# A change to a kernel

A Trainium2 kernel in raw Bass. Each change is traced through the code before it is run; then its result is given, and at the end why.

## The inputs

From the reference program:

~~~python
D_MODEL = 1024
BATCH = 1
SEQ = 256
DEPTH = 2
CHUNK = 64
EPS = 1e-6
N_A = DEPTH // 2
N_B = DEPTH - N_A
A_CHUNK = 128
A_DFF = 2 * D_MODEL
A_GROUPS = 8
A_GROUP_DIM = A_DFF // A_GROUPS
B_HEADS = 16
B_HEAD_DIM = D_MODEL // B_HEADS
N_LEFT_CHUNKS = 8
BAND = (N_LEFT_CHUNKS + 1) * CHUNK
MAX_REL = 256
ATTN_SCALE = B_HEAD_DIM ** -0.5
NEG_INF = -1e30
FFN_HIDDEN = -(-8 * D_MODEL // (3 * 256)) * 256
DEPTH_2 = 1
MEM_LEN = 256
HEAD_DIM = 64
NSA_HEADS = 8
NSA_KV_HEADS = 2
NSA_GROUP = NSA_HEADS // NSA_KV_HEADS
SB_HEADS = 8
MIX_WIDTH = (NSA_HEADS + SB_HEADS) * HEAD_DIM
CMP_LEN = 32
CMP_STRIDE = 16
CMP_HIDDEN = 256
SEL_BLOCK = 64
SEL_TOPK = 16
WINDOW = 512
Q_BLOCK = 128
ROT_DIM = HEAD_DIM // 4
ROPE_THETA = 500000.0
MEM_HEADS = 4
D_FF = 2816
NORM_EPS = 1e-6
NEG = -1e30
FORCE_SCORE = 1e4
KV_W = NSA_KV_HEADS * HEAD_DIM
IN_COLS = sum(IN_SPLITS)
_drawn_inputs = setup_inputs
def setup_inputs(seed=0):
    out = dict(first_inputs(seed))
    for name, value in second_inputs(seed + 1).items():
        if name != "x":
            out[name + "_2"] = value
    return out
def setup_inputs(seed=0):
    import zlib
    import numpy as np
    out = dict(_drawn_inputs(seed))
    spreads = {}
    factors = {'a_sgu_norm': 5.47,
     'kv_norm': 8.0,
     'b_norm': 8.0,
     'b_rel_bias': 5.303,
     'ffn_norm': 2.988,
     'nsa_q_norm_2': 8.0,
     'nsa_kc_norm_2': 8.0,
     'nsa_ks_norm_2': 8.0,
     'nsa_kw_norm_2': 8.0,
     'cmp_pos_k_2': 8.0,
     'cmp_pos_v_2': 3.128,
     'mem_x_norm_2': 8.0,
     'mem_kv_norm_2': 8.0,
     'mem_q_norm_2': 8.0,
     'mem_k_norm_2': 8.0,
     'ffn2_norm_2': 3.257}
    for name, (base, spread) in spreads.items():
        noise = np.random.default_rng([zlib.crc32(name.encode()), seed]).standard_normal(out[name].shape)
        drawn = base * np.exp(spread * noise) if base else spread * noise
        out[name] = __import__('jax').numpy.asarray(drawn.astype(out[name].dtype))
    for name, factor in factors.items():
        out[name] = (out[name] * factor).astype(out[name].dtype)
    return out
~~~

## The kernel

This version passes the check below. Parts that the changes do not touch are left out, as marked.

~~~python
from contextlib import ExitStack
import numpy as np
import concourse.bass as bass
from concourse import mybir
P = 128
F32 = mybir.dt.float32
F32R = mybir.dt.float32r
I32 = mybir.dt.int32
ALU = mybir.AluOpType
ACT = mybir.ActivationFunctionType
AX_X = mybir.AxisListType.X
TOK = 256
TT = TOK // P
D = 1024
KD = D // P
HEAD = 64
# ... lines 17 to 25 left out
B_HEADS = 16
# ... lines 27 to 36 left out
BLK = 512
# ... lines 38 to 57 left out
def build(nc, ins, out):
# ... lines 59 to 138 left out
    def banks(k):
        n_at[0] += k
        return n_at[0] - k
    def splits(k):
        m_at[0] += k
        return banks(k), m_at[0] - k
# ... lines 145 to 154 left out
        return dict(norm=tr, c=c, tr=t, cd=blocks(2), mem=between)
# ... lines 156 to 162 left out
    def banks_list(n):
        return list(range(banks(n), n_at[0]))
    def freed(n):
        before = len([x for x in ACT_FREED if x < n])
        return (s_afree, before + 1) if n in ACT_FREED else (s_tfree, n + 1 - before)
# ... lines 168 to 176 left out
    N_MIX = banks(16)
    M_MIX = m_at[0]
    m_at[0] += 8
    C_WOUT = blocks(2)
    F = [ffn_numbers()]
    T_KV = tile_splits()
    T_Q = tile_splits()
# ... lines 184 to 203 stand in the diff
    F.append(ffn_numbers())
    T_MIX2 = tile_splits()
    C_MIN = blocks(4)
    N_CSEL = banks(1)
    N_SB = [banks(4)]
    N_HEADS = banks(3)
    N_SB.append(banks(4))
    ACT_FREED = [n + h for n in N_SB for h in range(4)]
    C_MKV = blocks(1)
    STEPS2 = [(0, 0, (0, 1, 2, 3)), (0, 1, (0, 1, 2, 3))] + [(1, w, js) for w in range(2) for js in ((0, 1), (2, 3))]
    K_SW = 12
    N_S2, N_P2, T_ON = [], [], []
    N_S2.append(banks(2))
    N_S2.append(banks(2))
    N_P2.append(banks(2))
    N_CHT = banks(1)
    N_S2.append(banks(2))
    N_P2.append(banks(2))
    N_CKV = banks(2)
    N_S2.append(banks(2))
# ... lines 224 to 228 left out
    N_CP = banks(1)
    N_S2.append(banks(2))
    N_P2.append(banks(2))
    N_CO = banks(2)
    T_ON.append(splits(1))
    N_P2.append(banks(2))
    N_MKT = banks(1)
    T_ON.append(splits(1))
    C_MO = blocks(2)
    K_MATT = 24
    T_MX, N_MQT, N_S3, N_P3, T_MEMO = [splits(2), splits(2)], [], [], [], []
    N_MQT.append(banks(1))
    N_S3.append(banks(2))
    N_P3.append(banks(2))
    N_MQT.append(banks(1))
    N_S3.append(banks(2))
    T_MEMO.append(splits(1))
    N_P3.append(banks(2))
    T_FFN3 = [splits(2)]
    T_MEMO.append(splits(1))
# ... lines 249 to 255 stand in the diff
        def sem(name):
            return ctx.enter_context(nc.semaphore(name))
        acc = [ctx.enter_context(nc.psum_tensor(f"acc{i}", [P, BLK], F32)) for i in range(4)]
        tb = [ctx.enter_context(nc.psum_tensor(f"turn{i}", [P, BLK], F32)) for i in range(4)]
        raw = sb("raw", [P, RAW, UNIT])
# ... lines 261 to 274 left out
        xn = sb("xn", [P, TT, D])
# ... lines 276 to 279 left out
        after = sb("after", [P, P])
# ... lines 281 to 301 left out
        with ExitStack() as s:
# ... lines 303 to 305 left out
            val = sb("val", [P, TT, D], where=s)
            sc1 = sb("sc1", [P, 2, 2, BLK], where=s)
            pt1 = sb("pt1", [P, 2, BLK], where=s)
            mx1 = sb("mx1", [P, 12, 4], where=s)
            nm1 = sb("nm1", [P, 12, 4], where=s)
            sum1 = sb("sum1", [P, TT, B_HEADS], where=s)
            rs1 = sb("rs1", [P, TT, B_HEADS], where=s)
# ... lines 313 to 347 left out
                cmp_hl = [sb(f"cmp_{x}", [P, 2, 16, 32], F32R, where=s2) for x in ("high", "low")]
# ... lines 349 to 386 left out
        s_turned = sem("bank_filled")
        s_thi = sem("turned_high")
        s_tfree = sem("bank_read")
# ... lines 390 to 394 left out
        s_spr = sem("spatial_scaled")
        s_prod = sem("mixed_ready")
        s_max = sem("score_max")
        s_exp = sem("exp_done")
# ... lines 399 to 404 stand in the diff
        s_mixl = sem("mixer_loads")
        s_meml = sem("memory_loaded")
        s_ang = sem("angles_reduced")
        s_trig = sem("trig_done")
# ... lines 409 to 420 left out
        s_afree = sem("stick_weights")
# ... lines 422 to 441 left out
        def xt_rows(buf, hl, t, q):
            return xt[buf][:, hl, 4 * q:4 * q + 4, t * P:(t + 1) * P]
# ... lines 444 to 448 left out
        def spread(ap, dims):
            return bass.AP(ap.tensor, ap.offset, [list(ap.ap[0])] + dims)
# ... lines 451 to 483 left out
        def _(pool):
            chain = [0]
            def link(i):
                chain[0] += 1
                i.then_inc(s_pch, 1)
                pool.wait_ge(s_pch, chain[0])
# ... lines 490 to 514 left out
            def rsqrt_of(dst, src, n, width, ready, value, done):
                pool.wait_ge(ready, value)
# ... lines 517 to 565 left out
            pool.wait_ge(s_read, F[0]["cd"] + 2)
            table = ins["b_rel_bias"]
            pool.dma_start(rel[:], bass.AP(table.tensor, 2 * TOK + 1 - 384, [[1, P], [2 * TOK + 1, B_HEADS], [1, TOK]])
                           ).then_inc(s_stage, 16)
            pool.wait_ge(s_stage, 16)
            nc.gpsimd.memset(rel[0:HEAD, :, 0:HEAD], NEG).then_inc(s_rel, 1)
            pool.wait_ge(s_rel, 1)
            load_gain(G_FFN1)
            row_rsqrts(2)
            load_gain(G_MEMKV)
            pool.wait_ge(s_tfree, F[1]["norm"][1][0] + 2)
            pool.dma_start(xn[:], ins["mem_2"][0].rearrange("(t p) d -> p t d", p=P)).then_inc(s_meml, 16)
            for i, name in enumerate(("mem_q_norm_2", "mem_k_norm_2")):
                pool.dma_start(mgain[:, i], across(ins[name], HEAD)).then_inc(s_meml, 16)
            row_rsqrts(2)
            load_gain(G_FINAL)
            load_gain(G_FFN2)
            row_rsqrts(4)
            load_gain(G_MIX)
# ... lines 585 to 587 left out
            for i, v in enumerate(THETA ** (-np.arange(0, ROT, 2, dtype=np.float32) / np.float32(ROT))):
                link(nc.gpsimd.memset(freq[:, i:i + 1], float(np.float32(v))))
            link(nc.gpsimd.memset(posi[:], 0))
            for i, name in enumerate(("nsa_q_norm_2", "nsa_ks_norm_2", "nsa_kw_norm_2", "nsa_kc_norm_2")):
                pool.dma_start(gain12[:, i, :], across(ins[name], HEAD)).then_inc(s_mixl, 16)
            for i, x in enumerate("kv"):
# ... lines 594 to 607 left out
        def _(act):
            done = [0]
            def split_to(n):
                for u in range(done[0], min(n, N_UNITS)):
# ... lines 612 to 615 left out
                    nc.scalar.activation(w_hi[:, u % RING, 0:kt * w], raw[:, u % RAW, 0:kt * w],
                                         ACT.Copy).then_inc(s_hi, 1)
                done[0] = max(done[0], n)
            def squares(r, t, src, ready, value, plain=None):
                act.wait_ge(ready, value)
# ... lines 621 to 625 left out
            def high(n, dst):
                act.wait_ge(s_turned, n + 1)
                src = tb[n % 4][:]
                if len(dst.shape) == 3:
                    src = src.rearrange("p (k n) -> p k n", k=dst.shape[1])
                nc.scalar.activation(dst, src, ACT.Copy).then_inc(s_thi, 1)
# ... lines 632 to 643 left out
            def ffn(f):
                u0, c0, tr = U_FFN[f][0], F[f]["c"], F[f]["tr"]
                for b in range(FFN_NB):
# ... lines 647 to 649 left out
                    if b == 0:
                        act.wait_ge(s_rstd, RSQRTS.index((R_FFN[f], 1)) + 1)
# ... lines 652 to 665 left out
            def high_half(u, i):
                half = slice(i * UNIT // 2, (i + 1) * UNIT // 2)
                nc.scalar.activation(w_hi[:, u, half], raw[:, u % RAW, half], ACT.Copy).then_inc((s_phi, s_hi)[i], 1)
# ... lines 669 to 701 left out
            norm_stage(R_FFN0, 0, C_WOUT, F[0]["norm"], U_WOUT + 8)
            ffn(0)
            norm_stage(R_KV, 1, F[0]["cd"], T_KV, U_V)
            def read_values(b):
                act.wait_ge(s_used, U_V + 2 * b + 2)
                for t in range(TT):
                    last = nc.scalar.activation(val[:, t, b * BLK:(b + 1) * BLK], acc[2 * ((C_V + b) % 2) + t][:],
                                                ACT.Copy)
                last.then_inc(s_read, 1)
            def read_kq(i):
                act.wait_ge(s_used, U_KQ + i + 1)
                dst = (kt_, qt)[i % 2][:, 2 * (i // 2):2 * (i // 2) + 2, :].rearrange("p k n -> p (k n)")
                nc.scalar.activation(dst, acc[2 - 2 * (i % 2)][:], ACT.Copy).then_inc(s_kq, 1)
            def exps(i):
                g, t, js = STEPS1[i]
                nk = keys_of(t)
                for half in range(2):
                    act.wait_ge(s_max, 2 * i + half + 1)
                    for e, j in enumerate(js):
                        seg = sc1[:, i % 2, half, e * nk:(e + 1) * nk]
# ... lines 722 to 729 stand in the diff
                high_rows(T_Q, 1, t)
            split_to(U_KQ + 2)
            read_values(1)
            split_to(U_KQ + 4)
            read_kq(0)
# ... lines 735 to 739 left out
            split_to(U_KQ + 7)
            read_kq(3)
            split_to(U_KQ + 8)
            exps(1)
            read_kq(4)
# ... lines 745 to 753 stand in the diff
            read_kq(7)
# ... lines 755 to 760 stand in the diff
            high_rows(F[1]["norm"], 0, 0)
            split_to(U_O + 6)
            squares(R_FFN1, 0, X, s_row, 3, squares_out[:])
            split_to(U_O + 8)
            high_rows(F[1]["norm"], 0, 1)
# ... lines 766 to 772 left out
            high_rows(F[2]["norm"], 0, 0)
# ... lines 774 to 776 left out
            high_rows(F[2]["norm"], 0, 1)
# ... lines 778 to 785 left out
            def read_sqk(b, i):
                act.wait_ge(s_used, U_SQK[b] + i + 1)
                dst = (sqt, skt)[i][:, 2 * b:2 * b + 2, :].rearrange("p k n -> p (k n)")
                nc.scalar.activation(dst, acc[2 * i][:], ACT.Copy).then_inc(s_kq, 1)
            def stick_logs(b):
                if b:
                    act.wait_ge(s_sbpv, b)
                for h in range(4):
                    n = N_SB[b] + h
                    act.wait_ge(s_turned, n + 1)
                    nc.scalar.activation(stick[:, h, :], tb[n % 4][:, 0:384], ACT.Softplus, scale=SCALE).then_inc(s_sp, 1)
            def stick_weights(b):
                for h in range(4):
                    act.wait_ge(s_tri, 4 * b + h + 1)
                    nc.scalar.activation(stick[:, h, :], tb[(N_SB[b] + h) % 4][:, 0:384], ACT.Exp,
                                         scale=SCALE).then_inc(s_afree, 1)
            def stick_high(b):
                act.wait_ge(s_used, U_SQK[1] + 2)
                act.wait_ge(s_sbpv, b + 1)
                nc.scalar.activation(pair(xt_hl(0), 0, 4 + 2 * b), acc[(3, 1)[b]][:], ACT.Copy).then_inc(s_sbhi, 1)
            def exps2(i):
                t, w, js = STEPS2[i]
                nk = keys_of(t)
                for g in range(2):
# ... lines 810 to 815 left out
                    last.then_inc(s_afree, 1)
            def exps3(t):
                for half in range(2):
# ... lines 819 to 825 left out
                    last.then_inc(s_afree, 1)
            def high_memo(t):
                n = T_MEMO[t][0]
                act.wait_ge(s_turned, n + 1)
                nc.scalar.activation(xt[0][:, 0, 0:2, t * P:(t + 1) * P],
                                     tb[n % 4][:, 0:256].rearrange("p (k n) -> p k n", k=2), ACT.Copy).then_inc(s_thi, 1)
            split_to(U_MIN + 6)
            act.wait_ge(s_built, 3)
            nc.scalar.activation(ident_r[:], ident[:], ACT.Copy).then_inc(s_masks, 1)
            nc.scalar.activation(unseen_r[:], unseen[:], ACT.Copy).then_inc(s_masks, 1)
            nc.scalar.activation(ahead_r[:], ahead[:], ACT.Copy).then_inc(s_masks, 1)
# ... lines 837 to 850 left out
            nc.scalar.activation(cmp_hl[0][:], cmp_g, ACT.Copy).then_inc(s_chi, 1)
# ... lines 852 to 910 left out
        def _(dve):
# ... lines 912 to 914 left out
            def link(i):
                chain[0] += 1
                i.then_inc(s_dch, 1)
                dve.wait_ge(s_dch, chain[0])
            def split_to(n):
                for u in range(done[0], min(n, N_UNITS)):
                    kt, w, _ = units[u]
                    dve.wait_ge(s_hi, u + 1)
                    V.tensor_tensor(w_lo[:, u % RING, 0:kt * w], raw[:, u % RAW, 0:kt * w],
                                    w_hi[:, u % RING, 0:kt * w].bitcast(F32), ALU.subtract).then_inc(s_lo, 1)
                done[0] = max(done[0], n)
            def low(n, m, dst, hi):
                dve.wait_ge(s_thi, m + 1)
                src = tb[n % 4][:]
                if len(dst.shape) == 3:
                    src = src.rearrange("p (k n) -> p k n", k=dst.shape[1])
                V.tensor_tensor(dst, src, hi.bitcast(F32), ALU.subtract).then_inc(s_tfree, 1)
# ... lines 932 to 936 left out
            def scaled(src, r, g, t, dst=None, done=None):
                dve.wait_ge(s_rstd, RSQRTS.index((r, t)) + 1)
# ... lines 939 to 942 left out
            def gained(g, t, ready, value):
                dve.wait_ge(ready, value)
                dve.wait_ge(s_gain[g % 2], 16 * (g // 2 + g % 2))
                V.tensor_tensor(xn[:, t, :], X[:, t, :], gain_rows[:, g % 2, :], ALU.mult).then_inc(s_xn, 1)
# ... lines 947 to 1000 left out
            def copy_bank(n, dst, cols=BLK):
                dve.wait_ge(s_turned, n + 1)
                V.tensor_copy(dst, tb[n % 4][:, 0:cols]).then_inc(s_tfree, 1)
            def first_gained(t):
                dve.wait_ge(s_x[t], 16)
                for i in range(2):
                    dve.wait_ge(s_gainp, i + 1)
                    half = slice(i * BLK, (i + 1) * BLK)
                    V.tensor_tensor(xn[:, t, half], X[:, t, half], acc[2 * i + 1][:], ALU.mult).then_inc((s_xh, s_xn)[i], 1)
# ... lines 1010 to 1024 left out
            def mix_steps(b):
                for pos in MIX_AT.get(b, ()):
                    what, gp, i = MIX_ORDER[pos]
                    n = N_MIX + pos
                    if what == "mix":
                        dve.wait_ge(s_turned, n + 1)
                        V.tensor_tensor(mixed[:], tb[n % 4][:], sgu_gain[:, gp * BLK:(gp + 1) * BLK],
                                        ALU.mult).then_inc(s_tfree, 1)
                        dve.wait_ge(s_tfree, n + 1)
# ... lines 1034 to 1060 left out
            norm_stage(0, C_WOUT, U_WOUT + 7, None, R_FFN0, G_FFN0, F[0]["norm"])
# ... lines 1062 to 1065 left out
            def rel_bias(t, half, js, nk):
                first = rel[:, 2 * js[0] + half, 0:nk]
                return bass.AP(first.tensor, first.offset + nk - 1, [list(first.ap[0]), [2 * TOK, len(js)], [-1, nk]])
            def shift(i):
                g, t, js = STEPS1[i]
                nk, nh = keys_of(t), len(js)
                for half in range(2):
                    n = N_S1[i] + half
                    dve.wait_ge(s_turned, n + 1)
                    s3 = sc1[:, i % 2, half, :].rearrange("p (h k) -> p h k", h=nh)
                    V.scalar_tensor_tensor(s3, tb[n % 4][:].rearrange("p (h k) -> p h k", h=nh), SCALE,
                                           rel_bias(t, half, js, nk), ALU.mult, ALU.add).then_inc(s_tfree, 1)
                    dve.wait_ge(s_tfree, n + 1)
                    link(V.tensor_reduce(mx1[:, 2 * i + half, 0:nh], s3, AX_X, ALU.max))
                    V.tensor_scalar(nm1[:, 2 * i + half, 0:nh], mx1[:, 2 * i + half, 0:nh], -1.0, None,
                                    ALU.mult).then_inc(s_max, 1)
            def shares(i):
                for half in range(2):
# ... lines 1084 to 1099 stand in the diff
            split_to(U_KQ + 6)
            dve.wait_ge(s_rel, 1)
            shift(0)
            shares(0)
# ... lines 1104 to 1113 stand in the diff
            low_out(1, 0)
            shares(3)
            split_to(U_O + 3)
            low_out(0, 0)
# ... lines 1118 to 1125 stand in the diff
            low_out(0, 1)
            residual(2, C_O, U_O + 3, 0)
            gained(G_FFN1, 0, s_row, 3)
            split_to(U_O + 5)
            low_rows(F[1]["norm"], 0, 0)
# ... lines 1131 to 1134 left out
            low_rows(F[1]["norm"], 0, 1)
# ... lines 1136 to 1141 left out
            low_rows(F[2]["norm"], 0, 0)
# ... lines 1143 to 1188 left out
            dve.wait_ge(*freed(N_CSEL))
            for i in range(2):
                for g in range(2):
                    V.tensor_tensor(cmp_g[:, i, :, 16 * g:16 * g + N_CMP],
                                    spread(cmp_a[:, i, g, :], [[1, 16], [8, N_CMP]]),
                                    spread(pe_t[:, i, :], [[1, 16], [0, N_CMP]]), ALU.add).then_inc(s_cg, 1)
# ... lines 1195 to 1212 left out
            V.tensor_tensor(cmp_hl[1][:], cmp_g, cmp_hl[0][:].bitcast(F32), ALU.subtract).then_inc(s_clo, 1)
# ... lines 1214 to 1229 left out
            def stick_low(b):
                dve.wait_ge(s_sbhi, b + 1)
                V.tensor_tensor(pair(xt_hl(0), 1, 4 + 2 * b), acc[(3, 1)[b]][:], pair(xt_hl(0), 0, 4 + 2 * b).bitcast(F32),
                                ALU.subtract).then_inc(s_sbo, 1)
            split_to(U_MIN + 15)
            for i in range(2):
                dve.wait_ge(s_turned, N_HEADS + i + 1)
                dst = z[:, :, 2 * i * P:2 * (i + 1) * P].rearrange("p t (j n) -> p j t n", j=2)
                V.tensor_copy(dst, tb[(N_HEADS + i) % 4][:].rearrange("p (j t n) -> p j t n", j=2, t=2)
                              ).then_inc(s_tfree, 1)
# ... lines 1240 to 1243 left out
            def turned_hidden():
                dve.wait_ge(s_turned, N_CHT + 1)
# ... lines 1246 to 1252 left out
                last.then_inc(s_tfree, 1)
# ... lines 1254 to 1259 left out
            def compressed_heads():
                n = N_CKV
                dve.wait_ge(s_turned, n + 1)
                V.tensor_copy(kcn[:, 2, :], tb[n % 4][0:32, 0:HEAD]).then_inc(s_tfree, 1)
                dve.wait_ge(*freed(n))
                link(V.tensor_tensor(kcn[:, 0, :], kcn[:, 2, :], kcn[:, 2, :], ALU.mult))
                V.tensor_reduce(hss[0:32, 24:25], kcn[:, 0, :], AX_X, ALU.add).then_inc(s_hsq, 1)
                dve.wait_ge(s_turned, n + 2)
                V.tensor_tensor(vbd[:], spread(tb[(n + 1) % 4][:], [[0, 8], [1, HEAD]]),
                                spread(heads_of[:], [[1, 8], [0, HEAD]]), ALU.mult).then_inc(s_tfree, 1)
# ... lines 1270 to 1276 left out
            def compressed_scores():
                for g in range(2):
                    n = N_CS + g
                    dve.wait_ge(s_turned, n + 1)
                    V.tensor_tensor(shares[:, :, g],
                                    tb[n % 4][:, 0:P].rearrange("p (t j n) -> p t j n", t=2, j=4),
                                    spread(cmp_add[:], [[16, 2], [0, 4], [1, 16]]), ALU.add).then_inc(s_tfree, 1)
                dve.wait_ge(*freed(N_CS + 1))
                link(V.tensor_reduce(cmx[:], rows, AX_X, ALU.max))
                V.tensor_tensor(rows, rows, spread(cmx[:], [[1, 16], [0, 16]]), ALU.subtract).then_inc(s_cmx, 1)
            def compressed_shares():
                dve.wait_ge(s_cexp, 1)
                for g in range(2):
                    p4 = shares[:, :, g]
                    V.tensor_tensor(p4, p4, spread(cmp_keep[:], [[16, 2], [0, 4], [1, 16]]), ALU.mult).then_inc(s_cp, 1)
# ... lines 1292 to 1299 left out
            def compressed_out():
                for t in range(TT):
                    n = N_CO + t
                    dve.wait_ge(s_turned, n + 1)
                    V.tensor_tensor(heads3(on[:, t, :]), heads3(tb[n % 4][:]), per_head(wgt[:, 0, t, :]), ALU.mult
                                    ).then_inc(s_tfree, 1)
            def largest(n, nh, mx, nm):
                dve.wait_ge(s_turned, n + 1)
# ... lines 1308 to 1313 left out
            def shares2(i):
                for g in range(2):
                    if i:
                        dve.wait_ge(s_pv, K_SW + 2 * i - 1 + g)
                    copy_bank(N_P2[i] + g, pt2[:, g, :])
            def part_out(w, t):
# ... lines 1320 to 1322 left out
                dve.wait_ge(s_pv, K_SW + 2 * last_step + 2)
                V.tensor_tensor(heads3(xn[:, t, w * BLK:(w + 1) * BLK]), heads3(acc[1 + 2 * w][:]),
                                per_head(wgt[:, w + 1, t, :]), ALU.mult).then_inc(s_swr, 1)
            def sum_out(t):
                dve.wait_ge(*freed(N_CO + t))
                dve.wait_ge(s_swr, 2 * t + 2)
                link(V.tensor_tensor(on[:, t, :], on[:, t, :], xn[:, t, 0:BLK], ALU.add))
                V.tensor_tensor(on[:, t, :], on[:, t, :], xn[:, t, BLK:D], ALU.add).then_inc(s_o, 1)
            def low_on(t):
                low(T_ON[t][0], T_ON[t][1], xt_rows(0, 1, t, 0), xt_rows(0, 0, t, 0))
            def memory_keys():
# ... lines 1334 to 1339 left out
                V.tensor_tensor(heads, heads, spread(mrs[:, 8:16], [[4, TT], [1, 4], [0, HEAD]]), ALU.mult).then_inc(s_mq, 1)
# ... lines 1341 to 1346 left out
            def query_squares(t):
# ... lines 1348 to 1351 left out
                dve.wait_ge(s_rstd, RSQRTS.index((R_MEMX, t)) + 1)
                V.scalar_tensor_tensor(sums, sums, rx, spread(rx, [[0, 4]]), ALU.mult, ALU.mult).then_inc(s_hsq, 1)
# ... lines 1354 to 1358 left out
            def turned_queries(t):
                n = N_MQT[t]
                dve.wait_ge(s_turned, n + 1)
                V.tensor_copy(mqt[:, 0:2, t * P:(t + 1) * P], tb[n % 4][:, 0:256].rearrange("p (k n) -> p k n", k=2)
                              ).then_inc(s_tfree, 1)
            def shift3(t):
                for half in range(2):
                    n = N_S3[t] + half
                    mx = mx3[:, 2 * t + half, 0:2]
                    dve.wait_ge(s_turned, n + 1)
# ... lines 1369 to 1376 left out
            def memory_out(t):
                link(V.reciprocal(rs3[:, t, :], sum3[:, t, :]))
                dve.wait_ge(s_pv, K_MATT + 2 * t + 2)
                V.tensor_tensor(xn[:, t, 0:256].rearrange("p (h d) -> p h d", d=HEAD),
                                acc[2 + t][:, 0:256].rearrange("p (h d) -> p h d", d=HEAD),
                                spread(rs3[:, t, :], [[1, 4], [0, HEAD]]), ALU.mult).then_inc(s_o, 1)
            def low_memo(t):
# ... lines 1384 to 1386 left out
                V.tensor_tensor(lo, tb[n % 4][:, 0:256].rearrange("p (k n) -> p k n", k=2), hi.bitcast(F32),
                                ALU.subtract).then_inc(s_tfree, 1)
# ... lines 1389 to 1455 left out
        def _(pe):
            mm = nc.tensor.matmul
            def take(n):
                if n >= 4:
                    pe.wait_ge(*freed(n - 4))
                return tb[n % 4]
            def turn(n, sources, before=None):
                b = take(n)
                for i, src in enumerate(sources):
                    last = nc.tensor.transpose(b[:, i * P:(i + 1) * P], src, ident[:])
                    if i == 0 and before:
                        last.then_inc(before, 1)
                last.then_inc(s_turned, 1)
# ... lines 1469 to 1489 left out
            def by_columns_start(u0, c, src, tr, hooks={}, first_half=None):
                for t in range(TT):
                    tok = slice(t * P, (t + 1) * P)
                    if not (first_half and t == 0):
                        pe.wait_ge(*freed(tr[t][0] + 1))
                    for i in range(4):
# ... lines 1496 to 1498 left out
                        if t == 0 and first_half:
                            first_half(i)
                            pe.wait_ge(*freed(tr[t][0] + i % 2))
# ... lines 1502 to 1556 left out
            def ffn(f, g, tail, hooks={}, late=False):
# ... lines 1558 to 1570 left out
                by_rows_all(ud, FFN_NB, F[f]["cd"], ht_hl, lambda i: pe.wait_ge(*freed(tr[i][0])),
                            lambda: turn_hidden(FFN_NB - 1), tail)
            def mix_steps(b):
                for pos in MIX_AT.get(b, ()):
# ... lines 1575 to 1577 left out
                    if what == "mix":
# ... lines 1579 to 1582 left out
                        last.then_inc(s_turned, 1)
# ... lines 1584 to 1601 left out
            def mixed_turned(i):
                pe.wait_ge(*freed(N_MIX + MIX_ORDER.index(("tr", i // 2, i % 2))))
# ... lines 1604 to 1619 left out
            def scores(i):
                g, t, js = STEPS1[i]
                nk = keys_of(t)
                pe.wait_ge(s_kq, 4 * (g + 1) - 2 * (i % 3 == 0))
                banks2 = [take(N_S1[i] + half) for half in range(2)]
                for e, j in enumerate(js):
                    for half in range(2):
                        rows = slice(HEAD * half, HEAD * half + HEAD)
                        last = mm(banks2[half][:, e * nk:(e + 1) * nk], qt[rows, j, t * P:(t + 1) * P], kt_[rows, j, 0:nk],
                                  start=True, stop=True)
                        if e == len(js) - 1:
                            last.then_inc(s_turned, 1)
            def turn_shares(i):
                for half in range(2):
                    pe.wait_ge(s_exp, 2 * i + half + 1)
                    turn(N_P1[i] + half, [sc1[:, i % 2, half, e * P:(e + 1) * P] for e in range(4)])
            def values(i):
                g, t, js = STEPS1[i]
                nk = keys_of(t)
                if i in (3, 5):
# ... lines 1640 to 1655 stand in the diff
                    if k % 4 == 2 and between:
                        between()
                    pe.wait_ge(s_lo, u + 1)
                    last = product(acc[2 * ((C_O + half) % 2) + t][:], [xt[0][:, hl, k, t * P:(t + 1) * P] for hl in range(2)],
                                   weights(u, k % 2, D, half * BLK, BLK), k == 0, k == KD - 1)
                    if (t, half) == (1, C_O % 2) and k % 2 == 1:
                        last.then_inc(s_used, 1)
                return last
# ... lines 1664 to 1667 left out
            pe.wait_ge(*freed(T_Q[1][0] + 1))
# ... lines 1669 to 1676 left out
            values(0)
            kq_tile(4, 0)
            scores(1)
            kq_tile(4, 1)
            kq_tile(5, 0)
# ... lines 1682 to 1715 stand in the diff
            turn_rows(F[1]["norm"], G_FFN1, 0)
            out_tile(1, near, 1)
            ffn(1, G_FFN1, lambda: turn_rows(F[2]["norm"], G_FFN2, 0), late=True)
            ffn(2, G_FFN2, lambda: turn_rows(T_MIX2, G_MIX, 0))
            by_columns_start(U_MIN, C_MIN, xt_hl(0), T_MIX2, {(0, 3): lambda: turn_rows(T_MIX2, G_MIX, 1)})
            def sqk_tile(b, i, e):
# ... lines 1722 to 1724 left out
                for k in range(KD):
                    last = product(acc[2 * i][:, e * TOK:(e + 1) * TOK], weights(u, k, 256, e * P, P),
# ... lines 1727 to 1729 left out
            def compressed_inputs():
# ... lines 1731 to 1739 left out
                last.then_inc(s_turned, 1)
            def stick_group(j, two, stop):
                diagonal = spread(unseen_r[:], [[0, 2], [1, P]])
                for c0, n, k0 in ((0, TOK, 0), (TOK, P, P)):
                    for half in range(2):
                        rows = slice(HEAD * half, HEAD * half + HEAD)
                        mm(two[half][:, c0:c0 + n], skt[rows, j, k0:k0 + P], sqt[rows, j, TOK - n:TOK],
                           start=k0 == 0, stop=False)
                return [mm(bank[:].rearrange("p (a n) -> p a n", a=2)[:, :, 0:P], ident_r[:], diagonal, start=False, stop=stop)
                        for bank in two]
            def stick_scores(b):
                pe.wait_ge(s_masks, 3)
                for j in range(2):
                    two = [take(N_SB[b] + 2 * j + half) for half in range(2)]
                    for last in stick_group(2 * b + j, two, True):
                        last.then_inc(s_turned, 1)
            def stick_sums(b, j):
                two = [tb[(N_SB[b] + 2 * j + half) % 4] for half in range(2)]
                pe.wait_ge(s_sp, 4 * b + 2 * j + 2)
                stick_group(2 * b + j, two, False)
                for half in range(2):
                    h = 2 * j + half
                    mm(two[half][:, 0:384], upto[:], stick[:, h, :], start=False, stop=False)
# ... lines 1763 to 1769 stand in the diff
                    mm(o[:, c0:c0 + TOK], z[:, 0, v0:v0 + HEAD], stick[:, h, 0:TOK], start=True, stop=False)
                    last = mm(o[:, c0 + P:c0 + TOK], z[:, 1, v0:v0 + HEAD], stick[:, h, TOK:384], start=False, stop=True)
                last.then_inc(s_sbpv, 1)
            def compressed_unit(n):
                i, l0 = n // 2, 8 * (n % 2)
                pe.wait_ge(s_lo, U_CMP + n + 1)
                for l in range(l0, l0 + 8):
                    last = product(acc[0][0:32, i * CMP_HID:(i + 1) * CMP_HID], [x[:, i, l, :] for x in cmp_hl],
                                   weights(U_CMP + n, l % 8, CMP_HID), l == 0, l == 15)
                last.then_inc(s_used, 1)
            def memory_product(i, t):
                pe.wait_ge(s_lo, U_MKV + i + 1)
                for k in range(KD):
                    last = product(acc[2 - 2 * t][:, i * 256:(i + 1) * 256],
# ... lines 1784 to 1787 left out
            def turned_hidden():
# ... lines 1789 to 1793 left out
                last.then_inc(s_turned, 1)
            def compressed_heads():
                pe.wait_ge(*freed(N_CHT))
# ... lines 1797 to 1799 left out
                last.then_inc(s_turned, 1)
# ... lines 1801 to 1803 left out
                last.then_inc(s_turned, 1)
            def compressed_keys():
                pe.wait_ge(s_ckn, 1)
                b = take(N_CKT)
                nc.tensor.transpose(b[:, 0:32], kcn[:, 0:2, :], ident[0:32, 0:32]).then_inc(s_turned, 1)
            def compressed_scores():
                pe.wait_ge(*freed(N_CKT))
                for g in range(2):
# ... lines 1812 to 1818 left out
                    last.then_inc(s_turned, 1)
            def compressed_shares():
# ... lines 1821 to 1825 left out
                last.then_inc(s_turned, 1)
            def compressed_out():
                pe.wait_ge(*freed(N_CP))
                for t in range(TT):
                    b = take(N_CO + t)
                    last = mm(b[:], cmp_st[:, t * P:(t + 1) * P], vbd[:].rearrange("p h d -> p (h d)"), start=True, stop=True)
                    last.then_inc(s_turned, 1)
            def scores2(i):
                t, w, js = STEPS2[i]
                nk, nh = keys_of(t), len(js)
# ... lines 1836 to 1841 left out
                for bank in banks2:
                    mm(bank[:].rearrange("p (h k) -> p h k", h=nh)[:, :, nk - P:nk], ident_r[:],
                       spread(ahead_r[:], [[0, nh], [1, P]]), start=False, stop=True).then_inc(s_turned, 1)
            def turn_shares2(i):
                for g in range(2):
                    pe.wait_ge(*freed(N_S2[i] + g))
                    turn(N_P2[i] + g, [sc2[:, i % 2, g, e * P:(e + 1) * P] for e in range(4)])
            def values2(i):
                t, w, js = STEPS2[i]
                nk = keys_of(t)
                if t == 1 and js[0] == 0:
                    pe.wait_ge(s_swr, w + 1)
                for g in range(2):
                    pe.wait_ge(*freed(N_P2[i] + g))
# ... lines 1856 to 1862 left out
                    last.then_inc(s_pv, 1)
            def turn_on(t):
                pe.wait_ge(s_o, 5 + t)
# ... lines 1866 to 1943 left out
            pe.wait_ge(*freed(T_ON[0][0]))
# ... lines 1945 to 1950 left out
            def memory_query(t):
                pe.wait_ge(s_lo, U_MQ + 1)
                pe.wait_ge(*freed(T_MX[t][0] + 1))
# ... lines 1954 to 1961 left out
            def memory_scores(t):
                pe.wait_ge(*freed(N_MQT[t]))
                two = [take(N_S3[t] + half) for half in range(2)]
                for j in range(2):
                    for half in range(2):
# ... lines 1967 to 1969 left out
                        if j == 1:
                            last.then_inc(s_turned, 1)
            def memory_turn(t):
                for half in range(2):
                    pe.wait_ge(*freed(N_S3[t] + half))
                    turn(N_P3[t] + half, [sc3[:, t, half, e * P:(e + 1) * P] for e in range(4)])
            def memory_values(t):
                for half in range(2):
                    pe.wait_ge(*freed(N_P3[t] + half))
# ... lines 1979 to 1983 left out
                    last.then_inc(s_pv, 1)
            def turn_memo(t):
                pe.wait_ge(s_o, 7 + t)
                turn(T_MEMO[t][0], [xn[:, t, k * P:(k + 1) * P] for k in range(2)])
            def memo_tile(t):
                pe.wait_ge(s_lo, U_MEMO + 1)
                pe.wait_ge(*freed(T_MEMO[t][0]))
# ... lines 1991 to 2000 left out
            pe.wait_ge(*freed(T_ON[1][0]))
# ... lines 2002 to 2046 left out
~~~

## The check

Each version is built for the chip and then run in the instruction-level simulator with its race detector on. The run must end, and the outputs must be finite and agree with the reference within bounds. A version can fail by a data race, a semaphore race, a deadlock, NaN or inf, wrong values, a read of memory that it has not written, or a refusal by the build. The simulator fills memory that was never written with NaN and refuses most reads of bytes that still belong to an earlier tile.

## Change 1, to the kernel above

~~~diff
--- before.py
+++ after.py
@@ -184,20 +184,23 @@
     C_V = blocks(2)
     STEPS1 = [(g, t, [4 * g + j for j in js]) for g in range(2)
               for t, js in ((1, (0, 1)), (1, (2, 3)), (0, (0, 1, 2, 3)))]
-    N_S1, N_P1, T_O = [], [], {}
-    for i in range(3):
+    N_S1, N_P1, N_R1 = [], [], {}
+    OUT_AT = [(1, 0), (0, 0), (1, 1), (0, 1)]
+    for i in range(2):
         N_S1.append(banks(2))
         N_P1.append(banks(2))
     N_S1.append(banks(2))
-    T_O[1, 0] = splits(1)
+    N_R1[1, 0] = banks(1)
     N_P1.append(banks(2))
-    T_O[0, 0] = splits(1)
+    N_S1.append(banks(2))
+    N_R1[0, 0] = banks(1)
+    N_P1.append(banks(2))
     for i in (4, 5):
         N_S1.append(banks(2))
-    for i in (4, 5):
-        N_P1.append(banks(2))
-    T_O[1, 1] = splits(1)
-    T_O[0, 1] = splits(1)
+    N_P1.append(banks(2))
+    N_R1[1, 1] = banks(1)
+    N_P1.append(banks(2))
+    N_R1[0, 1] = banks(1)
     C_O = blocks(2)
     F.append(ffn_numbers(True))
     T_MEM = F[1]["mem"]
@@ -249,7 +252,7 @@
     T_FFN3.append(splits(2))
     C_MEMO = blocks(2)
     F.append(ffn_numbers(tr=T_FFN3))
-    ACT_FREED += [n + g for n in N_S2 + N_S3 for g in range(2)]
+    ACT_FREED += [n + g for n in N_S2 + N_S3 for g in range(2)] + list(N_R1.values())
     with ExitStack() as ctx:
         def sb(name, shape, dt=F32, where=ctx):
             return where.enter_context(nc.sbuf_tensor(name, shape, dt))
@@ -399,6 +402,9 @@
         s_pv = sem("pv_done")
         s_kq = sem("keys_queries_read")
         s_o = sem("attn_out")
+        s_rs = sem("attn_sums_inverted")
+        s_ohi = sem("attn_out_high")
+        s_olo = sem("attn_out_low")
         s_xs = sem("x_scaled")
         s_stage = sem("stage_loads")
         s_rel = sem("rel_masked")
@@ -722,8 +728,14 @@
                         last = nc.scalar.activation(seg, seg, ACT.Exp, bias=nm1[:, 2 * i + half, e:e + 1],
                                                     accum_out=sum1[:, t, 2 * j + half:2 * j + half + 1])
                     last.then_inc(s_exp, 1)
+            def read_sums(t, g):
+                n = N_R1[t, g]
+                act.wait_ge(s_turned, n + 1)
+                nc.scalar.activation(xn[:, t, g * BLK:(g + 1) * BLK], tb[n % 4][:], ACT.Copy).then_inc(s_afree, 1)
             def high_out(t, g):
-                high(T_O[t, g][0], xt_rows(0, 0, t, g))
+                act.wait_ge(s_o, OUT_AT.index((t, g)) + 1)
+                nc.scalar.activation(xt_rows(0, 0, t, g), xn[:, t, g * BLK:(g + 1) * BLK].rearrange("p (k n) -> p k n", k=4),
+                                     ACT.Copy).then_inc(s_ohi, 1)
             split_to(U_KQ + 1)
             read_values(0)
             for t in range(TT):
@@ -745,9 +757,11 @@
             split_to(U_O + 1)
             exps(2)
             read_kq(5)
+            read_sums(1, 0)
             split_to(U_O + 2)
             exps(3)
             read_kq(6)
+            read_sums(0, 0)
             high_out(1, 0)
             split_to(U_O + 3)
             high_out(0, 0)
@@ -755,6 +769,8 @@
             split_to(U_O + 4)
             exps(4)
             exps(5)
+            read_sums(1, 1)
+            read_sums(0, 1)
             high_out(1, 1)
             high_out(0, 1)
             split_to(U_O + 5)
@@ -1084,16 +1100,18 @@
                     if i:
                         dve.wait_ge(s_pv, 2 * i - 1 + half)
                     copy_bank(N_P1[i] + half, pt1[:, half, :])
+            def sums_inverted(t, g):
+                dve.wait_ge(s_exp, 2 * (3 * g + 3 - t))
+                V.reciprocal(rs1[:, t, 8 * g:8 * g + 8], sum1[:, t, 8 * g:8 * g + 8]).then_inc(s_rs, 1)
             def heads_out(t, g):
-                rs = rs1[:, t, 8 * g:8 * g + 8]
-                dve.wait_ge(s_exp, 2 * (3 * g + 3 - t))
-                link(V.reciprocal(rs, sum1[:, t, 8 * g:8 * g + 8]))
+                dve.wait_ge(*freed(N_R1[t, g]))
                 dve.wait_ge(s_pv, 2 * (3 * g + 3 - t))
-                V.tensor_tensor(xn[:, t, g * BLK:(g + 1) * BLK].rearrange("p (h d) -> p h d", d=HEAD),
-                                acc[2 * t + 1][:].rearrange("p (h d) -> p h d", d=HEAD),
-                                spread(rs, [[1, 8], [0, HEAD]]), ALU.mult).then_inc(s_o, 1)
+                both = xn[:, t, g * BLK:(g + 1) * BLK]
+                V.tensor_tensor(both, acc[2 * t + 1][:], both, ALU.mult).then_inc(s_o, 1)
             def low_out(t, g):
-                low(T_O[t, g][0], T_O[t, g][1], xt_rows(0, 1, t, g), xt_rows(0, 0, t, g))
+                dve.wait_ge(s_ohi, OUT_AT.index((t, g)) + 1)
+                V.tensor_tensor(xt_rows(0, 1, t, g), xn[:, t, g * BLK:(g + 1) * BLK].rearrange("p (k n) -> p k n", k=4),
+                                xt_rows(0, 0, t, g).bitcast(F32), ALU.subtract).then_inc(s_olo, 1)
             split_to(U_KQ + 1)
             for t in range(TT):
                 low_rows(T_Q, 1, t)
@@ -1104,10 +1122,12 @@
             split_to(U_KQ + 8)
             shift(1)
             shares(1)
+            sums_inverted(1, 0)
             shift(2)
             split_to(U_O + 1)
             heads_out(1, 0)
             shares(2)
+            sums_inverted(0, 0)
             shift(3)
             split_to(U_O + 2)
             heads_out(0, 0)
@@ -1118,8 +1138,10 @@
             shift(4)
             shift(5)
             shares(4)
+            sums_inverted(1, 1)
             heads_out(1, 1)
             shares(5)
+            sums_inverted(0, 1)
             split_to(U_O + 4)
             low_out(1, 1)
             heads_out(0, 1)
@@ -1640,16 +1662,20 @@
                     pe.wait_ge(s_o, 2 - t)
                 for half in range(2):
                     pe.wait_ge(*freed(N_P1[i] + half))
-                    for e, j in enumerate(js):
-                        h = 2 * j + half
-                        for kk in range(t + 1):
-                            last = mm(acc[2 * t + 1][:, (h % 8) * HEAD:(h % 8 + 1) * HEAD],
-                                      pt1[:, half, e * nk + kk * P:e * nk + (kk + 1) * P],
-                                      val[:, kk, h * HEAD:(h + 1) * HEAD], start=kk == 0, stop=kk == t)
-                    last.then_inc(s_pv, 1)
-            def turn_heads_out(t, g, ready):
-                pe.wait_ge(s_o, ready)
-                turn(T_O[t, g][0], [xn[:, t, k * P:(k + 1) * P] for k in range(4 * g, 4 * g + 4)])
+                for e, j in enumerate(js):
+                    for kk in range(t + 1):
+                        for half in range(2):
+                            h = 2 * j + half
+                            last = mm(acc[2 * t + 1][HEAD * half:HEAD * half + HEAD, (j % 4) * P:(j % 4 + 1) * P],
+                                      val[:, kk, h * HEAD:(h + 1) * HEAD],
+                                      pt1[:, half, e * nk + kk * P:e * nk + (kk + 1) * P], start=kk == 0, stop=kk == t)
+                            if e == len(js) - 1 and kk == t:
+                                last.then_inc(s_pv, 1)
+            def turn_sums(t, g):
+                pe.wait_ge(s_rs, OUT_AT.index((t, g)) + 1)
+                turn(N_R1[t, g], [spread(rs1[:, t, 8 * g + 2 * j:8 * g + 2 * j + 2], [[1, 2], [0, HEAD]]) for j in range(4)])
+            def out_ready(t, g):
+                pe.wait_ge(s_olo, OUT_AT.index((t, g)) + 1)
             def out_tile(t, half, g, between=None):
                 for k in range(4 * g, 4 * g + 4):
                     u = U_O + k // 2
@@ -1682,34 +1708,35 @@
             turn_shares(1)
             scores(2)
             kq_tile(5, 1)
+            turn_sums(1, 0)
             values(1)
             kq_tile(6, 0)
             turn_shares(2)
             scores(3)
             kq_tile(6, 1)
+            turn_sums(0, 0)
             values(2)
-            turn_heads_out(1, 0, 1)
             kq_tile(7, 0)
             turn_shares(3)
-            turn_heads_out(0, 0, 2)
             kq_tile(7, 1)
             values(3)
             scores(4)
-            pe.wait_ge(*freed(T_O[0, 0][0]))
             pe.wait_ge(s_kq, 8)
+            out_ready(0, 0)
             near, far = C_O % 2, 1 - C_O % 2
             out_tile(0, far, 0, lambda: scores(5))
             out_tile(0, near, 0)
             turn_shares(4)
+            turn_sums(1, 1)
             values(4)
             turn_shares(5)
+            turn_sums(0, 1)
             pe.wait_ge(s_o, 3)
             out_tile(1, far, 0)
-            turn_heads_out(1, 1, 3)
             values(5)
-            pe.wait_ge(*freed(T_O[1, 1][0]))
-            out_tile(1, far, 1, lambda: turn_heads_out(0, 1, 4))
-            pe.wait_ge(*freed(T_O[0, 1][0]))
+            out_ready(1, 1)
+            out_tile(1, far, 1)
+            out_ready(0, 1)
             out_tile(0, near, 1)
             out_tile(0, far, 1).then_inc(s_half, 1)
             out_tile(1, near, 0)
@@ -1763,7 +1790,7 @@
                     mm(two[half][:, P:TOK], after[:], stick[:, h, TOK:384], start=False, stop=True).then_inc(s_tri, 1)
             def stick_values(b):
                 for h in range(4):
-                    pe.wait_ge(s_afree, 4 * b + h + 1)
+                    pe.wait_ge(*freed(N_SB[b] + h))
                     half, c0 = h % 2, (h // 2) * TOK
                     v0 = AT_SV + (4 * b + h) * HEAD
                     o = acc[(3, 1)[b]][HEAD * half:HEAD * half + HEAD, :]
~~~

### Trace

1. Hunks in order.
 - Numbering: `T_O` (four `splits(1)`) becomes `N_R1` (four `banks(1)`). P4, R(1,1), P5, R(0,1) now follow S4, S5.
 - `ACT_FREED` gains the four `N_R1` banks.
 - New semaphores `s_rs`, `s_ohi`, `s_olo`.
 - ACT: `read_sums` copies a bank into `xn` and increments `s_afree`. `high_out` reads `xn` instead of a bank. Calls are placed after exps(2), exps(3) and exps(5).
 - DVE: `sums_inverted` is split off. `heads_out` multiplies acc by `xn` in place. `low_out` reads `xn`.
 - PE: `values` writes a transposed product into partition halves of acc[2t+1]. `turn_sums` transposes spread `rs1`. `out_ready` waits on `s_olo`.
 - PE order of calls is rearranged.
 - `stick_values` waits on `freed(...)` instead of a literal `s_afree` count.

2. Bank numbers, relative to B, the first of N_S1:
 - S0 0,1; P0 2,3; S1 4,5; P1 6,7; S2 8,9
 - R(1,0) 10; P2 11,12; S3 13,14; R(0,0) 15; P3 16,17
 - S4 18,19; S5 20,21; P4 22,23; R(1,1) 24; P5 25,26; R(0,1) 27

 The total is 28. Before, it was 12+2+1+2+1+4+4+2 = 28, so later banks keep their numbers. The printed PE calls follow: scores(2) 8,9; turn_sums(1,0) 10; turn_shares(2) 11,12; scores(3) 13,14; turn_sums(0,0) 15; turn_shares(3) 16,17; scores(4), scores(5), turn_shares(4), turn_sums(1,1), turn_shares(5), turn_sums(0,1). `s_turned` therefore rises in number order. The split numbers lose four, and so do the `s_thi` increments, since `high_out` no longer calls `high`.

3. Is the layout of `values` right? Head h = 2j+half lands on partitions 64·half..+63, columns (j%4)·128..+127, so k = j and the row is half·64+d. That is feature 128j + 64·half + d, which `xt_rows(0, hl, t, g)` wants. For the sums, source j of `turn_sums` is rs1[q, t, 8g+2j+half] repeated 64 times. Transposed, it sits at row half·64+d and column q. The factors match.

4. Do interleaved starts clear each other? At t=1 the order is kk=0 half 0, kk=0 half 1, kk=1 half 0, kk=1 half 1. The Trainium skill's PSUM page limits a first matmul's clear to the bank times the quadrants written. Half 0 writes quadrants 0 and 1, half 1 writes 2 and 3. The next j starts only after the previous j has finished both kk. No partial sum is lost.

5. Operands: `turn_sums` reads SBUF with a free step of 0, dims [2, 64], 128 columns into 128 partitions. Its partition dim is the tensor's own. DVE `heads_out` has one PSUM input and one SBUF input, and `read_sums` writes fp32 SBUF. No rule shown forbids these.

6. First writer of each moved read. `rs1` is written by `sums_inverted(1,0)` after `s_exp` >= 2·(0+3-1) = 4, which is exps(0) and exps(1). PE waits `s_rs` >= 1. `xn[:,1,0:512]` is written by ACT after `s_turned` reaches bank 10. PE's earlier transposes of `xn` for T_Q precede that on its queue, and matmuls complete in program order. DVE then waits on `freed(10)`, an `s_afree` count, and on `s_pv` 4. The first part is ordered.

7. Now the counts on `s_tfree`. `freed(n)` returns `(s_tfree, n + 1 - before)`, so waits through it adapt when ACT frees more banks. Which waits bypass it? In `shift(i)`, which the diff leaves alone, the product does `.then_inc(s_tfree, 1)` and then `dve.wait_ge(s_tfree, n + 1)` with n = N_S1[i] + half. That literal assumes every bank up to n was freed on `s_tfree`.
 - shift(0), half 0: n = B. Banks 0..B give B+1 increments. The wait is met.
 - shift(2), half 1: n = B+9. No R bank is below it, so B+10 increments meet B+10.
 - shift(3), half 0: n = B+13. Bank B+10 is R(1,0), released by `read_sums` on `s_afree`. Increments up to and including this one number B+13. The wait asks for B+14.

8. Could another increment supply the missing one? The printed incrementers of `s_tfree` (`low`, `copy_bank`, `shift`, the mix step and so on) are all DVE instructions. The DVE queue itself is halted at this wait, so none of its later releases (bank 14 in half 1, shares(3)) can issue. On ACT, `high` increments `s_thi` and `read_sums` increments `s_afree`. The omitted ACT lines are not visible. The base count agreed exactly, since `freed` and the literal n+1 describe the same number when no ACT bank is below. An extra increment would have made both wrong.

9. Is shift(3) reached? DVE order is shift(1), shares(1), sums_inverted(1,0), shift(2), heads_out(1,0), shares(2), sums_inverted(0,0), shift(3). heads_out(1,0) needs read_sums(1,0), which follows exps(2). That needs shift(2), already done, and bank 10. PE's take(10) waits on bank 6, freed by shares(1). shares(2) needs turn_shares(2) after exps(2), and its `s_pv` waits need values(1), which PE issues before turn_shares(2). scores(3) takes banks 13 and 14, needing 9 (shift(2)) and 10 (read_sums). All are supplied, so DVE arrives and its multiply-add issues, then it waits.

10. What follows: `tensor_reduce` and `s_max` for step 3 never happen. ACT stops in exps(3), and PE stops in turn_shares(3) on `s_exp`. No chain leads back to an `s_tfree` increment. shift(4) and shift(5) would be short by two in the same way.

11. Remaining places. Pool's `pool.wait_ge(s_tfree, F[1]["norm"][1][0] + 2)` is also literal and is now four late in counts, so its load would move later. It is met after the DVE stop and does not decide. `stick_values` was converted to `freed`, which fits the four earlier `s_afree` increments. `out_ready` indices follow `OUT_AT`, and ACT and DVE issue the outs in that same order (1,0), (0,0), (1,1), (0,1).

12. Weighing: layout, accumulation bits and early ordering hold. The literal wait in `shift(3)` is short by one on every schedule, and no race is seen before it. The forecast is that DVE waits for ever and the run hangs.

Verdict before the run: it deadlocks (chance of passing: 3 in 100).

### Result

The version was refused by the build.

~~~text
AssertionError: matmul: the stationary operand (lhsT) lowers to [[32, 128], [1, 2], [0, 64]], which must be a [K, M] pattern with exactly one free dimension (got 3 dims including the partition dim); slice or rearrange lhsT so its free dims merge (the compiler back end: "RHS AP can only have one free dimension")
  line 1477, in build: @block.tensor
  line 1711, in _: turn_sums(1, 0)
  line 1676, in turn_sums: turn(N_R1[t, g], [spread(rs1[:, t, 8 * g + 2 * j:8 * g + 2 * j + 2], [[1, 2], [0, HEAD]]) for j in range(4)])
  line 1487, in turn: last = nc.tensor.transpose(b[:, i * P:(i + 1) * P], src, ident[:])
~~~

## Trying a fix

The message refuses a stationary operand [[32, 128], [1, 2], [0, 64]] at `turn_sums(1, 0)`. Row 32 is TT * B_HEADS of `rs1`; [1, 2] and [0, 64] are the free dims of the change's `spread(rs1...)`. `turn` passes it to `transpose` as the stationary operand, allowed one free dim; steps 1 and 0 cannot merge. Step 5 overlooked this. All four calls need contiguous 128-column sources. The `xn` slice that `read_sums` later overwrites is idle, so DVE can write the repeated reciprocals there. Step 7's deadlock is still behind the refusal: `shift` waits for a literal `n + 1`, B+14 against B+13. Pool's literal `s_tfree` wait, four late, likely reaches banks that need its own load. Both should use `freed`.

~~~diff
--- before.py
+++ after.py
@@ -580,5 +580,5 @@
             row_rsqrts(2)
             load_gain(G_MEMKV)
-            pool.wait_ge(s_tfree, F[1]["norm"][1][0] + 2)
+            pool.wait_ge(*freed(F[1]["norm"][1][0] + 1))
             pool.dma_start(xn[:], ins["mem_2"][0].rearrange("(t p) d -> p t d", p=P)).then_inc(s_meml, 16)
             for i, name in enumerate(("mem_q_norm_2", "mem_k_norm_2")):
@@ -1092,5 +1092,5 @@
                     V.scalar_tensor_tensor(s3, tb[n % 4][:].rearrange("p (h k) -> p h k", h=nh), SCALE,
                                            rel_bias(t, half, js, nk), ALU.mult, ALU.add).then_inc(s_tfree, 1)
-                    dve.wait_ge(s_tfree, n + 1)
+                    dve.wait_ge(*freed(n))
                     link(V.tensor_reduce(mx1[:, 2 * i + half, 0:nh], s3, AX_X, ALU.max))
                     V.tensor_scalar(nm1[:, 2 * i + half, 0:nh], mx1[:, 2 * i + half, 0:nh], -1.0, None,
@@ -1103,5 +1103,6 @@
             def sums_inverted(t, g):
                 dve.wait_ge(s_exp, 2 * (3 * g + 3 - t))
-                V.reciprocal(rs1[:, t, 8 * g:8 * g + 8], sum1[:, t, 8 * g:8 * g + 8]).then_inc(s_rs, 1)
+                V.reciprocal(xn[:, t, g * BLK:(g + 1) * BLK].rearrange("p (h d) -> p h d", d=HEAD),
+                             spread(sum1[:, t, 8 * g:8 * g + 8], [[1, 8], [0, HEAD]])).then_inc(s_rs, 1)
             def heads_out(t, g):
                 dve.wait_ge(*freed(N_R1[t, g]))
@@ -1674,5 +1675,5 @@
             def turn_sums(t, g):
                 pe.wait_ge(s_rs, OUT_AT.index((t, g)) + 1)
-                turn(N_R1[t, g], [spread(rs1[:, t, 8 * g + 2 * j:8 * g + 2 * j + 2], [[1, 2], [0, HEAD]]) for j in range(4)])
+                turn(N_R1[t, g], [xn[:, t, k * P:(k + 1) * P] for k in range(4 * g, 4 * g + 4)])
             def out_ready(t, g):
                 pe.wait_ge(s_olo, OUT_AT.index((t, g)) + 1)
~~~

Each transpose now reads 128 contiguous columns. DVE writes `xn` after waits on score banks turned later than T_Q; `s_rs` orders PE's read, and `s_turned` orders ACT's overwrite. `freed` restores shift(3) to B+13 and Pool's wait to its former bank. The risks are a literal `s_tfree`, `s_thi` or `s_afree` count in a left-out line, and a buffer user not printed; the printed queues otherwise run through to the out tiles. Chance of passing: 77 in 100.

The patched version passed the check.

The run confirms that the refusal is gone and that the patched version passes; it was not run on a chip. The patch cures the fault for the check: every `turn_sums` source is now one run of 128 columns. The message asks for one free dimension only, so the try's "need contiguous 128-column sources" is stricter than the rule. The patch gives up transposing straight from `rs1`, which stays allocated with no printed user. That Pool's literal reaches banks needing its own load was a guess at left-out lines, and neither `freed` hunk was run alone.

## Why change 1 failed

The rule that decides is exactly one free dimension for a transpose's stationary operand; it comes from the message. Having the right number of columns does not satisfy it: the free dims [1, 2] and [0, 64] do not merge. Before the change, `turn_heads_out` gave the same `turn` slices `xn[:, t, k * P:(k + 1) * P]`, whose single free dimension kept the call legal.

On a chip. The build refuses this version, so no program exists and nothing reaches a chip.

The trace in hindsight. Step 5 went wrong. It saw the exact operand, "a free step of 0, dims [2, 64]", and closed with "No rule shown forbids these", which closes a step on the absence of a rule. It checked the column count and never asked whether the two dimensions merge. The printed `turn` and `spread` give the pattern, and the lines that the diff removes show that this call had not had such an operand before.

Steps 7 to 10 describe a second fault, the literal wait in `shift(3)`. A recount of the printed lines agrees, but that hang was not run, since the build refused first. The forecast of step 12, that the run hangs, was therefore wrong as a verdict: there was no run. The patched version waits on `freed(n)` there.

Step 11 said that Pool's literal wait, four counts too high, would merely be met later. Nothing printed shows that it is met in time, and once DVE has stopped for ever, as step 8 has it, no printed increment is left that could meet it. The patched version uses `freed` there too.

To carry over. When a change passes a view with several free dimensions, such as a broadcast or spread one, to a transpose or as a matmul's stationary operand, write out its pattern and check that the free dimensions merge into one.
